# A change to a kernel

A Trainium2 kernel in Tile. Each change is traced through the code before it is run; then its result is given, and at the end why.

## The inputs

From the reference program:

~~~python
D_MODEL = 1024
BATCH = 1
SEQ = 2048
DEPTH = 1
DEC_BATCH = 8
DEC_SEQ = 1
PAST_LEN = 512
PAGE_SIZE = 128
D_MIX = D_MODEL
D_ATT = D_MIX // 2
D_CHK = D_MIX - D_ATT
HEAD_DIM = 64
N_HEADS = D_ATT // HEAD_DIM
CHUNK = 128
CH_GROUP = 128
N_GROUPS = D_CHK // CH_GROUP
Q_BLOCK = 128
EPS = 1e-6
SCALE = HEAD_DIM ** -0.5
SPLIT_IDX = (D_ATT, 2 * D_ATT, 3 * D_ATT, 3 * D_ATT + N_HEADS, 4 * D_ATT + N_HEADS,
             4 * D_ATT + N_HEADS + D_CHK, 4 * D_ATT + N_HEADS + 2 * D_CHK)
D_IN = 4 * D_ATT + N_HEADS + 3 * D_CHK
kernel_name = 'hymba_fox_chunk_gmlp_decode_step'
_drawn_inputs = setup_inputs
def setup_inputs(seed: int = 0) -> dict:
    key = jax.random.key(seed)
    ks = jax.random.split(key, 16)
    f32 = jnp.float32
    n_pages = PAST_LEN // PAGE_SIZE
    n_used = DEC_BATCH * n_pages
    n_phys = n_used + (n_used + 3) // 4
    nrm = jax.random.normal
    x_prompt = nrm(ks[0], (BATCH, SEQ, D_MODEL), f32)
    x_sample = nrm(ks[1], (DEC_BATCH, DEC_SEQ, D_MODEL), f32)
    cache_k = nrm(ks[2], (DEPTH, n_phys, PAGE_SIZE, N_HEADS, HEAD_DIM), f32)
    cache_v = nrm(ks[3], (DEPTH, n_phys, PAGE_SIZE, N_HEADS, HEAD_DIM), f32)
    cache_logf = jax.nn.log_sigmoid(3.0 + nrm(ks[4], (DEPTH, n_phys, PAGE_SIZE, N_HEADS), f32))
    page_table = jax.random.permutation(ks[5], n_phys)[:n_used].reshape(DEC_BATCH, n_pages).astype(jnp.int32)
    g_norm = 1.0 + 0.02 * nrm(ks[6], (DEPTH, D_MODEL), f32)
    w_in = nrm(ks[7], (DEPTH, D_MODEL, D_IN), f32) * D_MODEL ** -0.5
    b_f = 3.0 + 0.5 * nrm(ks[8], (DEPTH, N_HEADS), f32)
    g_q = 1.0 + 0.02 * nrm(ks[9], (DEPTH, HEAD_DIM), f32)
    g_k = 1.0 + 0.02 * nrm(ks[10], (DEPTH, HEAD_DIM), f32)
    g_v = 1.0 + 0.02 * nrm(ks[11], (DEPTH, D_CHK), f32)
    w_s = nrm(ks[12], (DEPTH, N_GROUPS, CHUNK, CHUNK), f32) * CHUNK ** -0.5
    b_s = 1.0 + 0.1 * nrm(ks[13], (DEPTH, N_GROUPS, CHUNK), f32)
    w_out = nrm(ks[14], (DEPTH, D_MIX, D_MODEL), f32) * D_MIX ** -0.5
    return {'x_prompt': x_prompt, 'x_sample': x_sample, 'cache_k': cache_k, 'cache_v': cache_v,
            'cache_logf': cache_logf, 'page_table': page_table, 'g_norm': g_norm, 'w_in': w_in,
            'b_f': b_f, 'g_q': g_q, 'g_k': g_k, 'g_v': g_v, 'w_s': w_s, 'b_s': b_s, 'w_out': w_out}
def setup_inputs(seed=0):
    import zlib
    import numpy as np
    out = dict(_drawn_inputs(seed))
    spreads = {}
    factors = {'cache_logf': 3.08, 'g_norm': 2.721, 'g_q': 25.047, 'g_v': 7.463}
    for name, (base, spread) in spreads.items():
        noise = np.random.default_rng([zlib.crc32(name.encode()), seed]).standard_normal(out[name].shape)
        drawn = base * np.exp(spread * noise) if base else spread * noise
        out[name] = __import__('jax').numpy.asarray(drawn.astype(out[name].dtype))
    for name, factor in factors.items():
        out[name] = (out[name] * factor).astype(out[name].dtype)
    return out
~~~

## The kernel

This version passes the check below. Parts that the changes do not touch are left out, as marked.

~~~python
from contextlib import ExitStack
from itertools import chain
import concourse.bass as bass
import concourse.tile as tile
from concourse import bass_utils, mybir
from concourse.masks import make_identity
from concourse._compat import with_exitstack
F32 = mybir.dt.float32
F32R = mybir.dt.float32r
BF16 = mybir.dt.bfloat16
I32 = mybir.dt.int32
AF = mybir.ActivationFunctionType
# ... lines 13 to 16 left out
P = 128
SEQ = 2048
D = 1024
KT = D // P
NT = SEQ // P
NH = 8
HD = 64
NG = 4
EPS = 1e-6
SCALE = HD ** -0.5
BIG = 1e30
DB = 8
NPG = 4
D_IN = 3592
# ... lines 31 to 53 stand in the diff
PAIRS = (14,)
KSTART = 8
PACE = 800.0
SSTART = 10000.0
NBET = 2
GLAG = 2500.0
RLAG = 2800.0
LAG2 = [0.0] * 14 + [1500.0, 6000.0]
TLAG = 1300.0
TLAG0 = 1300.0
ACLAG = 5000.0
@with_exitstack
def hymba_step(ctx, tc, x_prompt, x_sample, cache_k, cache_v, cache_logf, page_table, g_norm, w_in,
# ... lines 67 to 72 left out
    xs = x_sample.rearrange("b s d -> (b s) d")
    w = w_in[0]
    wo = w_out[0]
# ... lines 76 to 87 left out
    const = ctx.enter_context(tc.tile_pool(name="const", bufs=1))
    big = ctx.enter_context(tc.tile_pool(name="big", bufs=16))
    med = ctx.enter_context(tc.tile_pool(name="med", bufs=11))
    wk = ctx.enter_context(tc.tile_pool(name="wk", bufs=WK))
    sm = ctx.enter_context(tc.tile_pool(name="sm", bufs=12))
    dr = ctx.enter_context(tc.tile_pool(name="dr", bufs=1, space=DRAM))
    cnt = [0]
    def tname(t):
        cnt[0] += 1
        return f"{t}_{cnt[0]}"
    def s8(dt=F32, t="s8"):
        return big.tile([P, 2048], dt, tag="s8", name=tname(t))
    def s4(dt=F32, t="s4"):
        return med.tile([P, D], dt, tag="s4", name=tname(t))
    def raw2():
        return med.tile([P, 512], F32, tag="raw", bufs=3, name=tname("raw"))
    def s2(dt=F32, t="s2"):
        return wk.tile([P, 512], dt, tag="t2", name=tname(t))
    def small(n):
        return sm.tile([P, 8], F32, tag="sm", name=tname("sm"))[:, :n]
    pool_of = {}
    def bank(tag, n=512):
        pool, bufs = pool_of[tag]
        return pool.tile([P, n], F32, tag=tag, bufs=bufs, name=tname(tag))
    class Pe:
        clock = 0.0
        waiting = []
        given = 0
        decode, side, steps = 1e12, 1e12, None
    def pe(ns):
        Pe.clock += ns
    def later(ns, fn):
        Pe.given += 1
        Pe.waiting.append((Pe.clock + ns, Pe.given, fn))
        Pe.waiting.sort(key=lambda w_: w_[:2])
    def pump(all_=False):
        while Pe.waiting and (all_ or Pe.waiting[0][0] <= Pe.clock):
            Pe.waiting.pop(0)[2]()
        if not all_ and Pe.clock >= Pe.side:
            m = next(mgen)
            mdone[0] += m
# ... lines 129 to 134 stand in the diff
    def transpose(out, in_, idn):
        nc.tensor.transpose(out, in_, idn)
        pe(109)
    ctx.enter_context(tc.manual_schedule(engines={mybir.EngineType.PE}))
    zero1 = const.tile([P, 1], F32, name="zero1")
    nc.vector.memset(zero1, 0.0)
    nc.scalar.activation(sm.tile([P, 8], F32, tag="sm", name="junk0")[:, :1], zero1, AF.Square, bias=zero1)
    ident = const.tile([P, P], F32, name="ident")
    make_identity(nc, ident)
    identb = const.tile([P, P], BF16, name="identb")
    nc.vector.tensor_copy(identb, ident)
    maskf = s2(t="maskf")[:, :P]
# ... lines 147 to 151 left out
    maskg = s2(t="maskg")[:, :P]
# ... lines 153 to 159 left out
    gT = const.tile([P, KT], F32, name="gT")
# ... lines 161 to 163 left out
    gvT = const.tile([P, NG], F32, name="gvT")
    bsb = const.tile([P, NG, P], F32, name="bsb")
    w00 = const.tile([DB, NG], F32, name="w00")
    fz_all = const.tile([P, NT, NH], F32, name="fz_all")
    last = const.tile([NH, 4], F32, name="last")
    wst = s4(F32R, "wst").rearrange("s (g t) -> s g t", g=NG)
    hTs = const.tile([P, KT, 40], F32R, name="hTs")
# ... lines 171 to 174 left out
    mT = dr.tile([512, SEQ], F32, name="mT")
    zT = dr.tile([512, SEQ], F32, name="zT")
# ... lines 177 to 183 left out
    tiny = dr.tile([3, DB, NH], F32, name="tiny")
# ... lines 185 to 189 left out
    def split(hi, lo, src, eng):
        if eng == "act":
            nc.scalar.copy(hi, src)
        elif eng == "dve":
            nc.vector.tensor_copy(hi, src)
        else:
            nc.gpsimd.tensor_scalar(hi, src, 1.0, 0.0, op0=ALU.mult, op1=ALU.add)
        nc.vector.tensor_tensor(lo, src, hi.bitcast(F32), op=ALU.subtract)
# ... lines 198 to 202 left out
        nc.vector.scalar_tensor_tensor(lo, src, g, hi.bitcast(F32), op0=ALU.mult, op1=ALU.subtract)
# ... lines 204 to 224 left out
    def load_unit(segs, raws=None, between=None):
        n = sum(m for _, m in segs)
        out = []
        for k in range(KT):
            if k % 2 == 0:
                hi, lo = (s4(F32R, t)[:, :2 * n].rearrange("p (k f) -> p k f", k=2) for t in ("wh", "wl"))
            raw = (raws[k] if raws else raw2())[:, :n]
# ... lines 232 to 241 left out
    def norm_tile(xa, xv, rows=P):
# ... lines 243 to 258 left out
    def turn_tile(i, hv):
# ... lines 260 to 263 left out
        for b in range(2):
            hi, lo = hT[c][b]
            pt = bank("tp")
# ... lines 267 to 272 left out
    def turn_sample(hv):
        pt = bank("tp")
# ... lines 275 to 287 left out
    def tok_products(unit, n, i):
        t = slice((i % 4) * P, (i % 4 + 1) * P)
        po = bank("acc")
        for k in range(KT):
            wh, wl = unit[k]
            hi, lo = (a[:, k % 4, t] for a in hT[i // 4][k // 4])
# ... lines 294 to 312 left out
    def norm_factors(src, n, width, rows=P):
        sq = s2(t="sq")[:rows, :n * width]
        nc.scalar.activation(sq, src, AF.Square, bias=zero1[:rows])
        ss = small(n)[:rows]
        nc.vector.tensor_reduce(ss, sq.rearrange("p (n d) -> p n d", n=n), axis=AX.X, op=ALU.add)
        return rstd_of(ss, n, rows, 1.0 / width)
    def scaled(src, r, n, width, rows=P):
        o = s2(t="nrm")[:rows]
        ov = o[:, :n * width].rearrange("p (n d) -> p n d", n=n)
        nc.vector.tensor_tensor(ov, src.rearrange("p (n d) -> p n d", n=n),
                                r.unsqueeze(2).to_broadcast([rows, n, width]), op=ALU.mult)
        return o, ov
    def mul_g(ov, a, b, gap, width, rows=P):
        nc.vector.tensor_tensor(ov[:, a:b], ov[:, a:b], gap.unsqueeze(1).to_broadcast([rows, b - a, width]),
                                op=ALU.mult)
    def qkv_tile(u, unit, i):
        po = yield from tok_products(unit, 392 if u == 3 else 384, i)
        t0 = i * P
# ... lines 331 to 335 left out
        if m:
# ... lines 337 to 339 left out
            def scale():
# ... lines 341 to 347 left out
                def turn():
                    pt = bank("tp")
                    for j in range(m // 2):
                        transpose(pt[:, j * P:(j + 1) * P], o[:, j * P:(j + 1) * P], ident)
                    hi, lo = s2(F32R, "qkh")[:, :cols], s2(F32R, "qkl")[:, :cols]
                    split(hi, lo, pt[:, :cols], "act")
                    for src, dst in ((hi, qk_hi), (lo, qk_lo)):
                        nc.sync.dma_start(dst[f0:f0 + cols, t0:t0 + P].rearrange("(j p) t -> p j t", p=P),
                                          src.rearrange("p (j t) -> p j t", t=P).bitcast(F32))
# ... lines 357 to 368 left out
    def gv_tile(unit, i):
        po = yield from tok_products(unit, 512, i)
        r = norm_factors(po, NG, P)
        hi, lo = s2(F32R, "gvh"), s2(F32R, "gvl")
        def scale():
            o, _ = scaled(po, r, NG, P)
            split(hi, lo, o, "act")
        def mix():
            mx = s2(t="mx")
            mx3 = mx.rearrange("c (g t) -> c g t", g=NG)
            for b in range(2):
# ... lines 380 to 384 left out
                for g2 in range(2):
                    g = 2 * b + g2
                    nc.vector.scalar_tensor_tensor(mx3[:, g], pm[:, g2, :P], gvT[:, g:g + 1], bsb[:, g],
                                                   op0=ALU.mult, op1=ALU.add)
                    nc.vector.scalar_tensor_tensor(mx3[:, g], pm[:, g2, P:], gvT[:, g:g + 1], mx3[:, g],
                                                   op0=ALU.mult, op1=ALU.add)
            nc.sync.dma_start(mixT[:, i * P:(i + 1) * P].rearrange("(g c) t -> c g t", c=P), mx3)
        later(RLAG, scale)
        later(LAG + LAG2[i], mix)
    def feat_steps(po, unit, f0, cp):
        for k in range(KT):
            wh, wl = unit[k]
            a, b = wh[:, f0:f0 + P], wl[:, f0:f0 + P]
            hi, lo = (t[:, k % 4] for t in hT[cp][k // 4])
            mm(po, a, hi, k == 0, False, 216)
            mm(po, a, lo, False, False, 216)
            mm(po, b, hi, False, k == KT - 1, 216)
            yield 648
    def twice_silu(po):
        th, sz = s2(t="th"), s2(t="sz")
        nc.scalar.activation(th, po, AF.Tanh, bias=zero1, scale=0.5)
        nc.vector.scalar_tensor_tensor(sz, th, 1.0, po, op0=ALU.add, op1=ALU.mult)
# ... lines 407 to 409 left out
    def u_steps(unit, f0, f, cp, tag, mx):
        nc.sync.dma_start(mx, cols_of(mixT, f, cp))
        po = bank(tag)
        yield from feat_steps(po, unit, f0, cp)
        nc.vector.scalar_tensor_tensor(mx, mx, 0.5, po, op0=ALU.mult, op1=ALU.mult)
    def zc_steps(unit, f0, f, cp, tag, mx):
        po = bank(tag)
        yield from feat_steps(po, unit, f0, cp)
        sz = twice_silu(po)
        nc.gpsimd.tensor_tensor(mx, mx, sz, op=ALU.mult)
        nc.sync.dma_start(cols_of(mT, f, cp), mx)
    def za_steps(unit, f0, f, cp, tag):
        po = bank(tag)
        yield from feat_steps(po, unit, f0, cp)
        nc.sync.dma_start(cols_of(zT, f, cp), twice_silu(po))
    def gates():
        ones8 = s2(t="ones8")[:NH]
        nc.vector.memset(ones8, 1.0)
        for r in range(2, 4):
            for b in range(4):
                nc.sync.dma_start(kx[:, r, b * 512:(b + 1) * 512], ones8)
        lf = s2(t="lf")[:, :NT * NH]
        lf3 = lf.rearrange("p (n h) -> p n h", h=NH)
        steps = log_sigmoid(lf, fz_all.rearrange("p n h -> p (n h)"), P, NT * NH, lambda n: s2(t="lsig")[:, :n])
        def step():
            if next(steps, 1) is None:
                later(GLAG, step)
# ... lines 437 to 456 stand in the diff
    am_s = dr.tile([B, D], F32, name="am_s")
    z_s = dr.tile([B, 512], F32, name="z_s")
    o_s = dr.tile([B, NPG, NH * 576], F32, name="o_s")
    def silu2(z):
        th = s2(t="th")[:B]
        nc.scalar.activation(th, z, AF.Tanh, bias=zero1[:B], scale=0.5)
        nc.vector.scalar_tensor_tensor(th, th, 1.0, z, op0=ALU.add, op1=ALU.mult)
        return th
    def from_ps(o, n=512):
        t = s2(t="ps")[:B, :n]
# ... lines 467 to 487 stand in the diff
        for (gi, o) in ((0, OQ), (1, OK)):
            src = from_ps(o)
            yield 5000
            r = norm_factors(src, NH, HD, rows=B)
            yield 3000
            t, ov = scaled(src, r, NH, HD, rows=B)
            mul_g(ov, 0, NH, gqk[:B, gi], HD, rows=B)
            qk.append(t)
        qn, kn = qk
# ... lines 497 to 499 left out
        t = s2(t="qk")[:B]
        nc.vector.tensor_tensor(t, qn, kn, op=ALU.mult)
        sself = small(NH)[:B]
        nc.vector.tensor_reduce(sself, t.rearrange("p (n d) -> p n d", n=NH), axis=AX.X, op=ALU.add)
        fz2 = small(NH)[:B]
        nc.sync.dma_start(fz2, p_s[:, OF:OF + NH])
        yield 3000
        nc.sync.dma_start(tiny[1], sself)
        nc.vector.tensor_tensor(fz2, fz2, bfb[:B], op=ALU.add)
        lf2 = small(NH)[:B]
        for _ in log_sigmoid(lf2, fz2, B, NH, small):
# ... lines 511 to 513 left out
        nc.sync.dma_start(tiny[0], lf2)
    dmas = [None, None]
    def page_loads(b, gs, jobs):
        prev = dmas.pop(0)
        for g in gs:
            at = pt_sb[0:1, b * NPG + g:b * NPG + g + 1]
            with (tc.issue_after(prev.ins) if prev is not None else ExitStack()):
                reg = nc.sync.value_load(at, min_val=0, max_val=n_phys - 1)
            for src, dst in jobs:
                ins = nc.sync.dma_start(dst(g), src[bass.ds(reg, 1)].rearrange("o p f -> (o p) f"))
        dmas.append(ins)
    def gates_and_scores(t):
        return (t[:, i * NPG * BH:(i + 1) * NPG * BH].rearrange("p (n m) -> p n m", n=NPG) for i in range(2))
    def decode_scores():
        keep = s2(t="keep")
        lfp, sc = gates_and_scores(keep)
        for b in range(B):
            hs = slice(b * NH, (b + 1) * NH)
            qb = s2(t="qb")
            nc.sync.dma_start(qb, q_s[b].partition_broadcast(P))
            for g in range(NPG):
                kb = s2(t="kb")
                page_loads(b, (g,), [(ck, lambda g: kb), (clf, lambda g: lfp[:, g, hs])])
                nc.gpsimd.tensor_tensor(kb, kb, qb, op=ALU.mult)
                nc.vector.tensor_reduce(sc[:, g, hs], kb.rearrange("p (n d) -> p n d", n=NH), axis=AX.X, op=ALU.add)
                yield DEC[0]
        nc.sync.dma_start(kept, keep)
    def decode_attention():
        keep = s8(t="keep")
        nc.sync.dma_start(keep[:, :512], kept)
# ... lines 544 to 550 stand in the diff
        for g in range(NPG):
            transpose(pt[:BH, g * P:(g + 1) * P], lfp[:, g], ident)
        nc.scalar.copy(lfT, pt[:BH])
        nc.vector.tensor_tensor_scan(cc, one, lfT, 0.0, op0=ALU.mult, op1=ALU.add)
        pt = bank("tp")
        for g in range(NPG):
# ... lines 557 to 571 stand in the diff
        nc.vector.tensor_tensor(own[:, 7:8], own[:, 4:5], own[:, 6:7], op=ALU.mult)
        nc.sync.dma_start(tiny[2].rearrange("b (h o) -> (b h) o", o=1), own[:, 7:8])
        yield DEC[1]
        pt = bank("tp")
        for g in range(NPG):
            transpose(pt[:, g * BH:(g + 1) * BH], lg[:, g * P:(g + 1) * P], ident[:BH, :BH])
        nc.scalar.copy(prT[:, :, :BH], pt[:, :NPG * BH].rearrange("p (n m) -> p n m", n=NPG))
        for b in range(B):
            hs = slice(b * NH, (b + 1) * NH)
            vb = s8(t="vb").rearrange("p (g f) -> p g f", g=NPG)
            page_loads(b, range(NPG), [(cv, lambda g: vb[:, g])])
            def summed(b=b, vb=vb):
                po = bank("tp")
                for g in range(NPG):
                    mm(po[g * 32:(g + 1) * 32], prT[:, g, b * NH:b * NH + 32], vb[:, g], True, True, 216)
                t = s2(t="ob")
                nc.scalar.copy(t, po)
                for g in range(NPG):
                    nc.sync.dma_start(o_s[b, g, :NH * 512].rearrange("(n f) -> n f", n=NH), t[g * 32:g * 32 + NH])
            later(DEC[3], summed)
            yield DEC[2]
    def decode_out():
        am = s4(t="am")[:B]
        a2 = am[:, :512]
# ... lines 596 to 613 stand in the diff
        p3 = pt[:, :KT * B].rearrange("p (k t) -> p k t", k=KT)
# ... lines 615 to 622 stand in the diff
            for k in range(KT):
                wh, wl = wo_hl[k, f]
                mm(po[:40], amT[:, k], wh, k == 0, False, 216)
                mm(po[:40], amT[:, k], wl, False, k == KT - 1, 216)
            t = s2(t="so")[:B]
            nc.scalar.copy(t, po[32:32 + B])
            nc.vector.tensor_tensor(t, t, po[:B], op=ALU.add)
# ... lines 630 to 650 stand in the diff
            units.append(nxt)
            if n + 1 < len(jobs):
                nxt = fill_weights(jobs[n + 1][0])
# ... lines 654 to 659 stand in the diff
                elif n % 3 == 1:
                    mxs[cp] = s2(t="mxu")
                    yield from u_steps(unit, 0, f, cp, "fl", mxs[cp])
# ... lines 663 to 668 stand in the diff
            yield 0
            yield from zc_steps(units[1], 0, f, cp, "fl", mx)
            if cp == 3:
                break
            yield 0
            while "k1" not in heads.get(NH - 1, {}):
                yield -1
            load_out_weights(0)
    def fillers():
        yield from filler()
        load_out_weights(1)
        yield from out_tiles()
    fgen = fillers()
    debt, hold = [0.0], [0.0]
    def fill(ns):
        debt[0] += ns
        while debt[0] > 0 and Pe.clock >= hold[0]:
            got = next(fgen, None)
            if got is None or got < 0:
                debt[0] = 0.0
                return
            if got == 0:
                hold[0] = Pe.clock + FGAP
            debt[0] -= got
    def load_keys(h):
        k2 = s8(F32R, "k2")
# ... lines 695 to 698 left out
    def load_values(hd):
        k1 = s8(F32R, "k1")
# ... lines 701 to 704 left out
        vst = s4(t="vst").rearrange("p (n e) -> p n e", e=HD)
        nc.sync.dma_start(vst, v_st[h])
        hd.update(k1=k1, vst=vst)
# ... lines 708 to 712 left out
    def load_queries(h, c):
        while (h, c) not in shifted:
            if next(mgen, None) is None:
                pump(all_=True)
        t = s4(F32R, "q2")
        a, cs = h * HD, slice(c * 512, (c + 1) * 512)
        nc.sync.dma_start(t[:HD, :512].bitcast(F32), qk_hi[a:a + HD, cs])
        nc.sync.dma_start(t[HD:, :512].bitcast(F32), qk_hi[a:a + HD, cs])
        nc.sync.dma_start(t[:HD, 512:].bitcast(F32), qk_lo[a:a + HD, cs])
        nc.sync.dma_start(t[HD:HD + 2, 512:].bitcast(F32), kx[h, 2:4, cs])
        nc.sync.dma_start(t[HD + 2:HD + 4, 512:].bitcast(F32), mrow[h, :, cs])
        return t
    def load_hi(h, c):
        t = s4(F32R, "q1")
        a, cs = h * HD, slice(c * 1024, (c + 1) * 1024)
        nc.sync.dma_start(t[:HD].bitcast(F32), qk_hi[a:a + HD, cs])
        nc.sync.dma_start(t[HD:HD + 2].bitcast(F32), kx[h, 2:4, cs])
        return t
    def maxima(hd):
        h = hd["h"]
        nxt = load_hi(h, 0)
        for c in range(2):
            q = nxt
            if c == 0:
                nxt = load_hi(h, 1)
            for i in range(8 * c, 8 * c + 8):
# ... lines 739 to 741 left out
                for n, (c0, m) in enumerate(cut):
                    sp = bank("tp")[:, :m]
# ... lines 744 to 753 left out
    def shifts(h, c, part):
        mx = sm.tile([P, 2, 4], F32R, tag="mx", bufs=2, name=tname("mx"))
        if c:
            m4 = small(4)
            nc.vector.tensor_reduce(m4, part, axis=AX.X, op=ALU.min)
        else:
            m4 = part[:, :, 0]
        nc.vector.tensor_scalar(mx[:, 0], m4, -1.0, None, op0=ALU.mult)
        nc.vector.scalar_tensor_tensor(mx[:, 1], m4, -1.0, mx[:, 0].bitcast(F32), op0=ALU.mult, op1=ALU.subtract)
        def turn():
            shifted.add((h, c))
            pt = bank("tp")
            transpose(pt[:8, :P], mx.rearrange("p r n -> p (r n)").bitcast(F32), ident)
            t = s2(t="mt")[:8, :P]
# ... lines 768 to 774 stand in the diff
            avq.pop(0)()
    due = {}
    nt = [0]
    qload = {}
    def flush(slot, fn=None):
        if slot in due and fn in (None, due[slot]):
            due.pop(slot)()
    def values(hd):
        h = hd["h"]
        for at, c in enumerate(QCS):
            q = qload.pop((h, c))
            acc = accs[at % 2]
            st = {}
            for kt in range(4 * c + 4):
                if kt == 4 * c + 4 - QLEAD:
# ... lines 790 to 792 left out
                n0 = max(0, kt - 4 * c) * P
                ns = max(512 - n0, 256) * 0.422
                sp = bank("sc")
                ks = slice(kt * P, (kt + 1) * P)
                mm(sp[:, n0:], hd["k1"][:, ks], q[:, n0:512], True, False, ns)
                if kt >= 4 * c:
                    mm(sp[:, n0:n0 + P], identb, maskb[:, 1], False, False, 56)
                mm(sp[:, n0:], hd["k2"][:HD + 4, ks], q[:HD + 4, 512 + n0:], False, True, ns)
                if kt == 0:
                    flush(at % 2)
# ... lines 803 to 818 stand in the diff
                    av, fin = st["av"], kt == 4 * c + 3
                    e = kt % 2
                    mm(av[e * HD:(e + 1) * HD, n0:], hd["vst"][:, kt], p[:, n0:], kt < 2, kt >= 4 * c + 2,
                       (512 - n0) * 0.844)
                    if fin:
                        t = s2(t="at")
                        nc.scalar.copy(t[:HD], av[HD:])
                        nc.vector.tensor_tensor(t[:HD], t[:HD], av[:HD], op=ALU.add)
                        nc.sync.dma_start(aT[h * HD:(h + 1) * HD, c * 512:(c + 1) * 512], t[:HD])
                        def add_up():
                            pt = bank("tp")
                            for j in range(4):
                                transpose(pt[:, j * P:(j + 1) * P], acc[:, j * P:(j + 1) * P], ident)
                            rs = small(4)
                            nc.vector.tensor_reduce(rs, pt.rearrange("p (j k) -> p j k", j=4), axis=AX.X, op=ALU.add)
                            nc.vector.reciprocal(rs, rs)
                            def done():
                                pt = bank("tp")
                                transpose(pt[:4, :P], rs, ident)
                                t = s2(t="rt")[:4, :P]
                                nc.scalar.copy(t, pt[:4, :P])
                                nc.sync.dma_start(rT[h, c * 512:(c + 1) * 512].rearrange("(n p) -> n p", p=P), t)
                                if h == NH - 1:
                                    finished[0] += 1
                                    for i in range(OFIRST if finished[0] == 1 else 0):
                                        prepare(i)
                            later(2000, done)
                        due[at % 2] = add_up
                        later(ACLAG, lambda: flush(at % 2, add_up))
                avq.append(step)
                if kt % AVB == AVB - 1 or kt == 4 * c + 3:
                    run_av(0)
                yield 2 * ns + (512 - n0) * 0.844
    MT = 17408 * 0.422
    VT = 17408 * 0.422 * 4
    heads = {}
    def all_maxima():
        for h in range(NH):
            yield from maxima(heads[h])
            if h + 1 < NH:
# ... lines 859 to 895 stand in the diff
            for n, k in enumerate(KORDER):
                wh, wl = wo_hl[k, f]
                mm(po, hi[:, k], wh, n == 0, False, 216)
                mm(po, hi[:, k], wl, False, False, 216)
                mm(po, lo[:, k], wh, False, n == KT - 1, 216)
                yield 648
            nc.vector.tensor_tensor(xy[:, fs], xy[:, fs], po, op=ALU.add)
            if i == NT - 1:
                nc.scalar.dma_start(y[i * P:(i + 1) * P, fs], xy[:, fs])
        if i < NT - 1:
            nc.scalar.dma_start(y[i * P:(i + 1) * P], xy)
    finished = [0]
    ins = {}
    def prepare(i):
        if i < NT and i not in ins and finished[0] > i // 4:
# ... lines 911 to 935 stand in the diff
            [(OGV, 512)], [(OU, 256), (OZC, 256)], [(OU + 256, 256), (OZC + 256, 256)], [(OZA, 512)]]
    WID = [sum(m for _, m in s) for s in SEGS]
    order = [3, 0, 1, 2, 4, 5, 6, 7]
    with ExitStack() as p1:
        psa = p1.enter_context(tc.tile_pool(name="psa", bufs=2, space=PSUM, reuse_waits="tile"))
        pool_of.update(acc=(psa, 4), tp=(psa, 2), pm=(psa, 2))
        normd = {0: norm_prompt(0)}
        raws = [s8(t="wraw") for _ in range(2)]
        units = {order[0]: load_unit(SEGS[order[0]], [raws[k // 4][:, (k % 4) * 512:(k % 4 + 1) * 512]
                                                      for k in range(KT)],
                                     lambda: turn_tile(0, normd.pop(0)))}
        normd[1] = norm_prompt(1)
        nc.sync.dma_start(pt_sb, page_table.rearrange("b n -> (b n)").unsqueeze(0))
        nc.sync.dma_start(gqk[:, 0], g_q[0].partition_broadcast(P))
        nc.sync.dma_start(gqk[:, 1], g_k[0].partition_broadcast(P))
        nc.vector.tensor_scalar(gqk[:, 0], gqk[:, 0], -SCALE, None, op0=ALU.mult)
        nc.sync.dma_start(bfb, b_f[0].partition_broadcast(P))
        nc.sync.dma_start(gvT, g_v[0].rearrange("(g c) -> c g", g=NG), allow_slow_non_contiguous=True)
# ... lines 954 to 956 left out
        wsr = s2(t="wsr")
        wsr3 = wsr.rearrange("t (g s) -> t g s", g=NG)
        nc.gpsimd.dma_start(wsr3, w_s[0].rearrange("g t s -> t g s"))
        nc.gpsimd.affine_select(wsr3, wsr3, pattern=[[0, NG], [-1, P]], compare_op=ALU.is_ge, fill=0.0,
                                base=0, channel_multiplier=1)
        def mix_weights():
            wsp = bank("tp")
            for g in range(NG):
                transpose(wsp[:, g * P:(g + 1) * P], wsr[:, g * P:(g + 1) * P], ident)
            wsp3 = wsp.rearrange("s (g t) -> s g t", g=NG)
            split(wst[:, :, :P], wst[:, :, P:], wsp3, "act")
        for pos, u in enumerate(order):
            unit = units.pop(u)
            nxt = order[pos + 1] if pos + 1 < len(order) else None
            group = []
            if u <= 4:
                for i in range(NT):
                    if pos == 0:
                        if i + 2 < NT:
                            normd[i + 2] = norm_prompt(i + 2)
                        if i + 1 == NT - 1:
                            pump(all_=True)
                            turn_tile(i + 1, normd.pop(i + 1))
                        elif i + 1 < NT - 1:
                            later(TLAG if i else TLAG0, lambda i=i: turn_tile(i + 1, normd.pop(i + 1)))
                        if i == 2:
                            mix_weights()
                            sample = norm_tile(xs, s4(t="xt")[:DB], DB)
                            later(20000, lambda: turn_sample(sample))
                    group.append(qkv_tile(u, unit, i) if u <= 3 else gv_tile(unit, i))
                    if i == NT - 2:
                        group.insert(0, sample_products(unit, WID[u], SEGS[u]))
                    if u == 4 and i == KSTART:
                        Pe.decode, Pe.steps = Pe.clock, chain(decode_qk(), decode_scores())
# ... lines 991 to 993 left out
                    if i == (NT - 2 if pos == 0 else 7):
                        units[nxt] = load_unit(SEGS[nxt])
                if u == 3:
                    gates()
            else:
                for cp in range(NCP):
                    for f in range(2):
                        if u < 7:
                            mx = s2(t="mxu")
                            of = 2 * (u - 5) + f
                            group = [u_steps(unit, f * P, of, cp, "acc", mx),
                                     zc_steps(unit, 256 + f * P, of, cp, "acc", mx)]
                        else:
                            group = [za_steps(unit, g * P, g, cp, "acc") for g in (2 * f, 2 * f + 1)]
                        if cp == NCP - 1 and f == 1:
                            group.insert(0, sample_products(unit, WID[u], SEGS[u]))
                        together(*group)
# ... lines 1011 to 1016 stand in the diff
        for _ in Pe.steps:
            pass
        pump(all_=True)
    psb = ctx.enter_context(tc.tile_pool(name="psb", bufs=1, space=PSUM, reuse_waits="tile"))
    pool_of.update(sc=(psb, NSC), tp=(psb, NTP), av=(psb, NAV), fl=(psb, 1))
    ring = []
# ... lines 1023 to 1028 stand in the diff
        mdone[0] += c
        fill(c * PRE)
        pump()
    qload[0, QCS[0]] = load_queries(0, QCS[0])
    for h in range(NH):
# ... lines 1034 to 1043 stand in the diff
            pump()
            while mdone[0] / MT < min(h + vdone / VT + AHEAD, NH):
                m = next(mgen, None)
                if m is None:
                    mdone[0] = NH * MT
                    break
                mdone[0] += m
                fill(m * (FILL if h < NH - 1 else FILL7))
                pump()
    run_av(0)
    pump(all_=True)
    hold[0] = 0.0
    last_phase[0] = True
    for _ in fgen:
# ... lines 1058 to 1063 left out
def kernel(**inputs):
# ... lines 1065 to 1067 left out
    from concourse import mybir as _mybir
    from concourse.bass_utils import run_bass_kernel_spmd as _run
    nc = _bacc.Bacc("TRN2", target_bir_lowering=False, num_devices=1)
    arrays, args = {}, []
    for name in _INS:
        a = _np.ascontiguousarray(inputs[name])
        arrays[f"in_{name}_dram"] = a
        args.append(nc.dram_tensor(f"in_{name}_dram", a.shape, _mybir.dt.from_np(a.dtype), kind="ExternalInput").ap())
    for i, (shape, dtype) in enumerate(_OUTS):
        dt = _mybir.dt.from_np(_np.dtype(dtype))
        args.append(nc.dram_tensor(f"out_{i}_dram", shape, dt, kind="ExternalOutput").ap())
# ... lines 1079 to 1082 left out
~~~

## The check

Each version is built for the chip and then run in the instruction-level simulator with its race detector on. The run must end, and the outputs must be finite and agree with the reference within bounds. A version can fail by a data race, a semaphore race, a deadlock, NaN or inf, wrong values, a read of memory that it has not written, or a refusal by the build. The simulator fills memory that was never written with NaN and refuses most reads of bytes that still belong to an earlier tile. Tile gives a tile its slot at its first write; tiles of one tag take their slots in the order in which the code first writes them, while other ready work may be reordered; a deadlock over slots is found when the kernel is built. The race detector takes semaphore waits and drains, with what follows from them, as order. Queue order serves between TensorE's matmuls and transposes, except in the row-tile case below; on another engine it does not order a compute instruction's write after an earlier compute instruction's read, whatever the distance. It also counts as data races, when nothing orders them, two engines on one PSUM bank and 32-partition quadrant, reads included; two matmuls from different row tiles of one tiling mode into one bank and quadrant; and two Pool instructions in which different Q7 cores both read or both write the same 16 partitions, the cores being counted from each operand's start partition. A wait on an engine's compute instruction covers its earlier compute instructions. Most reads of SBUF or PSUM bytes last written under another tensor's name are refused, padding included.

## Change 1, to the kernel above

~~~diff
--- before.py
+++ after.py
@@ -31,23 +31,28 @@
 OQ, OK, OV, OF = 0, 512, 1024, 1536
 OZA, OU, OGV, OZC = 1544, 2056, 2568, 3080
 NCP = 2
-FILL = 0.41
-FILL7 = 0.42
+FILL = 0.47
+FILL7 = 0.95
+FLAG = 7000.0
+WOLAG = 8000.0
+WOSTEP = 2500.0
+OLAG = 11000.0
+SLAG = 3000.0
 LAG = 6400.0
 AVB = 8
-WK = 10
+WK = 11
 FGAP = 1500.0
 NSC = 2
 NTP = 3
 NAV = 2
 QCS = (0, 1, 2, 3)
-DSUM = 4
 AHEAD = 0.6
 QLEAD = 3
 PRE = 1.2
 DEC = (3300, 15000, 26000, 14000)
-DSTART = 2
-OAHEAD = 2
+DSTART = 1
+DGATE = 6000.0
+OAHEAD = 3
 KORDER = (4, 5, 6, 7, 0, 1, 2, 3)
 WOENG = ('act',)
 OFIRST = 1
@@ -129,6 +134,9 @@
             Pe.side = Pe.clock + PACE if mdone[0] < AHEAD * MT else 1e12
         if not all_ and Pe.clock >= Pe.decode:
             Pe.decode = Pe.clock + (next(Pe.steps, None) or 1e12)
+    def until(ready):
+        while not ready():
+            Pe.waiting.pop(0)[2]()
     def mm(out, lhsT, rhs, start, stop, ns):
         nc.tensor.matmul(out, lhsT, rhs, start=start, stop=stop)
         pe(ns)
@@ -437,20 +445,23 @@
             else:
                 nc.sync.dma_start(lf_out.rearrange("(n p) h -> p n h", p=P), lf3, allow_slow_non_contiguous=True)
                 later(3000, turn)
-        def turn():
-            for b in range(4):
-                pt = bank("tp")
-                for j in range(4):
-                    transpose(pt[:NH, j * P:(j + 1) * P], lf3[:, 4 * b + j], ident)
-                lT, cs = s2(t="lT")[:NH], s2(t="cs")[:NH]
-                nc.scalar.copy(lT, pt[:NH])
-                nc.vector.tensor_tensor_scan(cs, ones8, lT, 0.0 if b == 0 else last[:, b - 1:b],
-                                             op0=ALU.mult, op1=ALU.add)
-                nc.vector.tensor_copy(last[:, b:b + 1], cs[:, 511:512])
+        def turn(b=0):
+            pt = bank("tp")
+            for j in range(4):
+                transpose(pt[:NH, j * P:(j + 1) * P], lf3[:, 4 * b + j], ident)
+            lT, cs = s2(t="lT")[:NH], s2(t="cs")[:NH]
+            nc.scalar.copy(lT, pt[:NH])
+            nc.vector.tensor_tensor_scan(cs, ones8, lT, 0.0 if b == 0 else last[:, b - 1:b],
+                                         op0=ALU.mult, op1=ALU.add)
+            nc.vector.tensor_copy(last[:, b:b + 1], cs[:, 511:512])
+            def parts():
                 ch, cl = s2(F32R, "ch")[:NH], s2(F32R, "cl")[:NH]
                 split(ch, cl, cs, "act")
                 for r, t in enumerate((ch, cl)):
                     nc.sync.dma_start(kx[:, r, b * 512:(b + 1) * 512], t.bitcast(F32))
+                if b < 3:
+                    turn(b + 1)
+            later(GLAG, parts)
         later(GLAG, step)
     B = DB
     BH = DB * NH
@@ -467,21 +478,28 @@
         nc.sync.dma_start(t, p_s[:, o:o + n])
         return t
     def decode_gate():
+        gvb = s2(t="gvb")[:B]
         gvp = from_ps(OGV)
-        gvn, _ = scaled(gvp, norm_factors(gvp, NG, P, rows=B), NG, P, rows=B)
-        gvb = s2(t="gvb")[:B]
         nc.sync.dma_start(gvb, g_v[0].partition_broadcast(B))
+        yield DGATE
+        r = norm_factors(gvp, NG, P, rows=B)
+        yield DGATE
+        gvn, _ = scaled(gvp, r, NG, P, rows=B)
         nc.vector.tensor_tensor(gvn, gvn, gvb, op=ALU.mult)
         nc.sync.dma_start(gvs_out, gvn)
+        u_, zc_ = from_ps(OU), from_ps(OZC)
         m2 = s2(t="m2")[:B]
         m3 = m2.rearrange("p (g c) -> p g c", g=NG)
         nc.vector.tensor_tensor(m3, gvn.rearrange("p (g c) -> p g c", g=NG),
                                 w00.unsqueeze(2).to_broadcast([B, NG, P]), op=ALU.mult)
         nc.vector.tensor_tensor(m3, m3, bsb[:B, :, 0:1].to_broadcast([B, NG, P]), op=ALU.add)
-        nc.vector.scalar_tensor_tensor(m2, m2, 0.5, from_ps(OU), op0=ALU.mult, op1=ALU.mult)
-        nc.vector.tensor_tensor(m2, m2, silu2(from_ps(OZC)), op=ALU.mult)
+        yield DGATE
+        nc.vector.scalar_tensor_tensor(m2, m2, 0.5, u_, op0=ALU.mult, op1=ALU.mult)
+        nc.vector.tensor_tensor(m2, m2, silu2(zc_), op=ALU.mult)
         nc.sync.dma_start(am_s[:, 512:], m2)
-        nc.sync.dma_start(z_s, silu2(from_ps(OZA)))
+        za_ = from_ps(OZA)
+        yield DGATE
+        nc.sync.dma_start(z_s, silu2(za_))
     def decode_qk():
         nc.sync.dma_start(vs_out, p_s[:, OV:OV + 512])
         qk = []
@@ -544,7 +562,10 @@
         lfp, sc = gates_and_scores(keep)
         prT = keep[:, 512:896].rearrange("p (n m) -> p n m", n=NPG)
         nc.vector.memset(prT[:, :, BH:], 0.0)
-        yield 5000
+        own = small(8)[:BH]
+        nc.sync.dma_start(own[:, 0:1], tiny[0].rearrange("b (h o) -> (b h) o", o=1))
+        nc.sync.dma_start(own[:, 1:2], tiny[1].rearrange("b (h o) -> (b h) o", o=1))
+        yield 8000
         one, lfT, cc = (s2(t=t)[:BH] for t in ("one", "lfT", "cc"))
         nc.vector.memset(one, 1.0)
         pt = bank("tp")
@@ -557,15 +578,14 @@
             transpose(pt[:BH, g * P:(g + 1) * P], sc[:, g], ident)
         lg = s2(t="lg")[:BH]
         nc.vector.tensor_tensor(lg, cc, pt[:BH], op=ALU.add)
-        own = small(8)[:BH]
-        nc.sync.dma_start(own[:, 0:1], tiny[0].rearrange("b (h o) -> (b h) o", o=1))
-        nc.sync.dma_start(own[:, 1:2], tiny[1].rearrange("b (h o) -> (b h) o", o=1))
         nc.vector.tensor_tensor(own[:, 0:1], own[:, 0:1], own[:, 1:2], op=ALU.add)
         nc.vector.tensor_tensor(own[:, 0:1], own[:, 0:1], cc[:, 511:512], op=ALU.add)
         nc.vector.tensor_reduce(own[:, 2:3], lg, axis=AX.X, op=ALU.min)
         nc.vector.tensor_tensor(own[:, 2:3], own[:, 2:3], own[:, 0:1], op=ALU.min)
+        yield DGATE
         nc.scalar.activation(lg, lg, AF.Exp, bias=own[:, 2:3], scale=-1.0, accum_out=own[:, 3:4])
         nc.scalar.activation(own[:, 4:5], own[:, 0:1], AF.Exp, bias=own[:, 2:3], scale=-1.0)
+        yield DGATE
         nc.vector.tensor_tensor(own[:, 5:6], own[:, 3:4], own[:, 4:5], op=ALU.add)
         nc.vector.reciprocal(own[:, 6:7], own[:, 5:6])
         nc.vector.tensor_scalar(lg, lg, own[:, 6:7], None, op0=ALU.mult)
@@ -596,18 +616,22 @@
         nc.sync.dma_start(am[:, 512:], am_s[:, 512:])
         prs = small(NH)[:B]
         nc.sync.dma_start(prs, tiny[2])
-        nc.vector.tensor_tensor(a2.rearrange("p (n d) -> p n d", n=NH),
-                                from_ps(OV).rearrange("p (n d) -> p n d", n=NH),
-                                prs.unsqueeze(2).to_broadcast([B, NH, HD]), op=ALU.mult)
+        v_ = from_ps(OV)
         o4, ob, zb = s8(t="o4")[:B], s2(t="ob")[:B], s2(t="zb")[:B]
         nc.sync.dma_start(o4.rearrange("b (g n d) -> b g n d", g=NPG, n=NH),
                           o_s.rearrange("b g (n x) -> b g n x", n=NH)[:, :, :, :HD])
+        nc.sync.dma_start(zb, z_s)
+        xys = s4(t="xys")[:B]
+        nc.sync.dma_start(xys, xs)
+        yield
+        nc.vector.tensor_tensor(a2.rearrange("p (n d) -> p n d", n=NH), v_.rearrange("p (n d) -> p n d", n=NH),
+                                prs.unsqueeze(2).to_broadcast([B, NH, HD]), op=ALU.mult)
         nc.vector.tensor_reduce(ob, o4.rearrange("b (g f) -> b f g", g=NPG), axis=AX.X, op=ALU.add)
-        nc.sync.dma_start(zb, z_s)
         nc.vector.tensor_tensor(a2, a2, ob, op=ALU.add)
         nc.vector.scalar_tensor_tensor(a2, a2, 0.5, zb, op0=ALU.mult, op1=ALU.mult)
-        return am
-    def out_sample(am):
+        yield
+        yield from out_sample(am, xys)
+    def out_sample(am, xys):
         pt = bank("tp")
         for k in range(KT):
             transpose(pt[:, k * B:(k + 1) * B], am[:, k * P:(k + 1) * P], ident[:B, :B])
@@ -615,8 +639,6 @@
         amT = s2(F32R, "amTs")[:, :KT * 40].rearrange("p (k t) -> p k t", k=KT)
         nc.vector.memset(amT.bitcast(F32), 0.0)
         split(amT[:, :, 0:B], amT[:, :, 32:32 + B], p3, "act")
-        xys = s4(t="xys")[:B]
-        nc.sync.dma_start(xys, xs)
         yield
         for f in range(2):
             po = bank("sc")
@@ -630,21 +652,26 @@
             xf = xys[:, f * 512:(f + 1) * 512]
             nc.vector.tensor_tensor(xf, t, xf, op=ALU.add)
         nc.sync.dma_start(ys, xys)
-    def fill_weights(o):
-        hi, lo = (s4(F32R, t).rearrange("p (k f) -> p k f", k=KT) for t in ("fh", "fl"))
-        for half in range(2):
-            raw = raw2().rearrange("p (k f) -> p k f", k=4)
-            nc.sync.dma_start(raw, w[half * 512:(half + 1) * 512, o:o + P].rearrange("(k p) f -> p k f", p=P))
+    def fill_weights(o, pair=None):
+        hi, lo = (t.rearrange("p (k f) -> p k f", k=KT) for t in pair or (s4(F32R, "fh"), s4(F32R, "fl")))
+        got = []
+        def halves(half, raw):
             for k in range(4):
                 kk = 4 * half + k
                 nc.gpsimd.tensor_scalar(raw[:, k], raw[:, k], gT[:, kk:kk + 1], 0.0, op0=ALU.mult, op1=ALU.add)
             sl = slice(4 * half, 4 * half + 4)
             nc.gpsimd.tensor_scalar(hi[:, sl], raw, 1.0, 0.0, op0=ALU.mult, op1=ALU.add)
             nc.gpsimd.tensor_tensor(lo[:, sl], raw, hi[:, sl].bitcast(F32), op=ALU.subtract)
-        return [(hi[:, k], lo[:, k]) for k in range(KT)]
+            got.extend((hi[:, k], lo[:, k]) for k in range(4 * half, 4 * half + 4))
+        for half in range(2):
+            raw = raw2().rearrange("p (k f) -> p k f", k=4)
+            nc.sync.dma_start(raw, w[half * 512:(half + 1) * 512, o:o + P].rearrange("(k p) f -> p k f", p=P))
+            later(FLAG * (1 + half), lambda half=half, raw=raw: halves(half, raw))
+        return got
+    first = []
     def filler():
         jobs = [(o + f * P, f) for f in range(4) for o in (OZA, OU, OZC)] if NCP < 4 else []
-        nxt = fill_weights(jobs[0][0]) if jobs else None
+        nxt = first.pop()
         mxs = {}
         units = []
         for n, (o, f) in enumerate(jobs):
@@ -654,6 +681,7 @@
             if n + 2 >= len(jobs):
                 continue
             unit = units.pop()
+            until(lambda: len(unit) == KT)
             for cp in range(NCP, 4):
                 if n % 3 == 0:
                     yield from za_steps(unit, 0, f, cp, "fl")
@@ -663,6 +691,7 @@
                 else:
                     yield from zc_steps(unit, 0, f, cp, "fl", mxs.pop(cp))
                 yield 0
+        until(lambda: len(units[0]) == len(units[1]) == KT)
         for cp in range(NCP, 4):
             mx = s2(t="mxu")
             yield from u_steps(units[0], 0, f, cp, "fl", mx)
@@ -768,7 +797,7 @@
             nc.scalar.copy(t, pt[:8, :P])
             for r in range(2):
                 nc.sync.dma_start(mrow[h, r, c * 512:(c + 1) * 512].rearrange("(n p) -> n p", p=P), t[4 * r:4 * r + 4])
-        later(1500, turn)
+        later(SLAG, turn)
     avq = []
     def run_av(keep):
         while len(avq) > keep:
@@ -803,16 +832,21 @@
                 p = ring[nt[0] % len(ring)]
                 nt[0] += 1
                 nc.scalar.activation(p[:, n0:], sp[:, n0:], AF.Exp, bias=zero1, scale=-1.0)
-                if kt == 0:
+                if kt == 0 or kt == 2 and c:
                     p0 = p
                 elif kt == 1:
                     if n0:
                         nc.gpsimd.memset(p[:, :n0], 0.0)
                         n0 = 0
                     nc.gpsimd.tensor_tensor(acc, p0, p, op=ALU.add)
+                elif kt == 3 and c:
+                    nc.vector.tensor_tensor(accd, p0, p, op=ALU.add)
+                elif kt % 4 == 3 and kt < 4 * c:
+                    nc.vector.tensor_tensor(accd, accd, p, op=ALU.add)
                 else:
-                    eng = nc.vector if kt % DSUM == DSUM - 1 else nc.gpsimd
-                    eng.tensor_tensor(acc[:, n0:], acc[:, n0:], p[:, n0:], op=ALU.add)
+                    nc.gpsimd.tensor_tensor(acc[:, n0:], acc[:, n0:], p[:, n0:], op=ALU.add)
+                    if kt == 4 * c + 1:
+                        nc.gpsimd.tensor_tensor(acc, acc, accd, op=ALU.add)
                 def step(kt=kt, p=p, n0=n0, acc=acc, c=c, st=st, at=at):
                     if kt == 0:
                         st["av"] = bank("av")
@@ -859,37 +893,46 @@
                 load_values(heads[h + 1])
     wo_hl = {}
     def load_out_weights(f):
-        for n, k in enumerate(KORDER):
+        tiles = []
+        def load(n, k):
             if n % 2 == 0:
-                t = s8(F32R, "wo")
+                tiles.append(s8(F32R, "wo"))
+            t = tiles[-1]
             hi, lo = (t[:, (2 * (n % 2) + r) * 512:(2 * (n % 2) + r + 1) * 512] for r in range(2))
             raw = raw2()
             nc.sync.dma_start(raw, wo[k * P:(k + 1) * P, f * 512:(f + 1) * 512])
-            split(hi, lo, raw, WOENG[n % len(WOENG)])
-            wo_hl[k, f] = hi, lo
+            def parts():
+                split(hi, lo, raw, WOENG[n % len(WOENG)])
+                wo_hl[k, f] = hi, lo
+            later(WOLAG, parts)
+        for n, k in enumerate(KORDER):
+            later(n * WOSTEP, lambda n=n, k=k: load(n, k))
     def rows_of(t, t0):
         return t[:, t0:t0 + P].rearrange("(k p) t -> p k t", p=P)
     def out_inputs(i):
         t0 = i * P
-        az = s4(t="az")
+        az, xy = s4(t="az"), s4(t="xy")
         a4, z4 = (az[:, b * 512:(b + 1) * 512].rearrange("p (k t) -> p k t", k=4) for b in range(2))
         m4, r4 = (s2(t=t).rearrange("p (k t) -> p k t", k=4) for t in ("m4", "r4"))
+        nc.sync.dma_start(m4, rows_of(mT, t0))
+        nc.sync.dma_start(z4, rows_of(zT, t0))
         nc.sync.dma_start(a4, rows_of(aT, t0))
-        nc.sync.dma_start(z4, rows_of(zT, t0))
-        nc.sync.dma_start(m4, rows_of(mT, t0))
         rv = rT[:, t0:t0 + P].rearrange("(k o) t -> o k t", o=2)
         for o in range(2):
             nc.sync.dma_start(r4[o * HD:(o + 1) * HD], rv[o].partition_broadcast(HD))
-        nc.gpsimd.tensor_tensor(z4, z4, r4, op=ALU.mult)
-        nc.vector.scalar_tensor_tensor(a4, a4, 0.5, z4, op0=ALU.mult, op1=ALU.mult)
-        am = s8(F32R, "am")
-        hi, lo = (am[:, r * D:(r + 1) * D].rearrange("p (k t) -> p k t", k=KT) for r in range(2))
-        split(hi[:, 4:], lo[:, 4:], m4, "act")
-        split(hi[:, :4], lo[:, :4], a4, "act")
-        return hi, lo
-    def out_products(i, hi, lo, tags):
-        xy = s4(t="xy")
-        nc.sync.dma_start(xy, x[i * P:(i + 1) * P])
+        nc.sync.dma_start(xy, x[t0:t0 + P])
+        got = {}
+        def parts():
+            nc.gpsimd.tensor_tensor(z4, z4, r4, op=ALU.mult)
+            am = s8(F32R, "am")
+            hi, lo = (am[:, r * D:(r + 1) * D].rearrange("p (k t) -> p k t", k=KT) for r in range(2))
+            split(hi[:, 4:], lo[:, 4:], m4, "act")
+            nc.vector.scalar_tensor_tensor(a4, a4, 0.5, z4, op0=ALU.mult, op1=ALU.mult)
+            split(hi[:, :4], lo[:, :4], a4, "act")
+            got.update(hi=hi, lo=lo, xy=xy)
+        later(OLAG, parts)
+        return got
+    def out_products(i, hi, lo, xy, tags):
         for f in range(2):
             fs = slice(f * 512, (f + 1) * 512)
             po = bank(tags[f])
@@ -911,25 +954,24 @@
             ins[i] = out_inputs(i)
     last_phase = [False]
     def out_tiles():
-        am = gs = None
+        gs = None
         for i in range(NT):
-            prepare(i)
-            while i not in ins :
-                yield -1
+            while i not in ins or not ins[i] or len(wo_hl) < 2 * KT:
                 prepare(i)
+                if last_phase[0]:
+                    Pe.waiting.pop(0)[2]()
+                else:
+                    yield -1
             for n in range(1, OAHEAD + 1):
                 prepare(i + n)
-            if i == 9:
+            if i == 8:
                 for _ in Pe.steps:
                     pass
                 pump(all_=True)
-                am = decode_out()
-            if i == 10:
-                gs = out_sample(am)
-                next(gs)
-            yield from out_products(i, *ins.pop(i), ("sc", "av") if last_phase[0] else ("fl", "fl"))
-            if i == 10:
+                gs = decode_out()
+            if gs is not None and i < 12:
                 next(gs, None)
+            yield from out_products(i, **ins.pop(i), tags=("sc", "av") if last_phase[0] else ("fl", "fl"))
     mgen = all_maxima()
     mdone = [0.0]
     SEGS = [[(0, 384)], [(384, 384)], [(768, 384)], [(1152, 392)],
@@ -1011,6 +1053,8 @@
                     if u == 7 and cp == 0:
                         heads[0] = load_keys(0)
                         load_values(heads[0])
+                        fw = s8(F32R, "fw")
+                        first.append(fill_weights(OZA, (fw[:, :D], fw[:, D:])))
                         Pe.side = Pe.clock + SSTART
                     if cp == 0 and nxt is not None:
                         units[nxt] = load_unit(SEGS[nxt])
@@ -1023,6 +1067,7 @@
     for t in [s8(t="p"), s8(t="p"), s4(t="p")]:
         ring += [t[:, a:a + 512] for a in range(0, t.shape[1], 512)]
     accs = [s2(t="acc") for _ in range(2)]
+    accd = s2(t="accd")
     Pe.side = 1e12
     while mdone[0] < AHEAD * MT:
         c = next(mgen)
@@ -1034,10 +1079,8 @@
         if h + 1 < NH:
             heads[h + 1] = load_keys(h + 1)
         vdone = 0.0
-        if h == DSTART - 1:
-            decode_gate()
         if h == DSTART:
-            Pe.decode, Pe.steps = Pe.clock, decode_attention()
+            Pe.decode, Pe.steps = Pe.clock, chain(decode_gate(), decode_attention())
         for c in values(heads[h]):
             vdone += c
             fill(c * (FILL if h < NH - 1 else FILL7))
~~~

### Trace

1. Hunks in order.
- Constants: fill rates, lags, `WK` 10→11, `DSTART` 2→1, `OAHEAD` 2→3; `DSUM` goes.
- `until` pops `Pe.waiting`.
- `gates`: `turn(b)` chains through `parts`.
- `decode_gate` becomes a generator on tag t2.
- `decode_attention`: `own` (tag sm) loads earlier, yields are added.
- `decode_out`/`out_sample` become one generator.
- `fill_weights` defers `halves`; the first job sits in s8 `fw`.
- `SLAG`; the new sum `accd` (t2).
- `load_out_weights` and `out_inputs` are deferred; `xy` is loaded with the inputs.
- `out_tiles` waits for non-empty inputs and 16 `wo_hl` entries.
- The main loop chains gate and attention.

2. Space. big is 16·8192 = 131072, med 11·4096 = 45056, raw 3·2048 = 6144, t2 11·2048 = 22528: 204800 bytes. The Trainium skill gives about 208 KiB usable per partition, leaving about 8,000. Printed constants: `ident` 512, `identb` 256, `bsb` 2048, `fz_all` 512, `hTs` 1280, then `gT`, `gvT`, `w00`, `last`, `zero1`, each padded to 32, at 160; 4768. `sm` is 384 and `mx` 64. That is 5216, leaving about 2,800 for `gqk`, `maskb`, `bfb` and `pt_sb`. `gqk` at [P,2,64] fp32 is 512 and a two-block bf16 `maskb` 512. Some declarations are left out, so the sum is not complete, but printed uses fit.

3. Denominator sums. c=0: kt 0 sets `p0`, kt 1 writes `acc`, kt 2 and 3 reach `else` because `c` is 0; `accd` is never read. c=1: kt 0,1 into `acc`; kt 2 sets `p0`; kt 3 writes `accd = p0 + p`, full width since 3 < 4; kt 4 adds to `acc`; kt 5 adds `p[:, n0:]` and then `accd`; kt 7 fails `kt < 4 * c` and goes to `acc`. c=3: 3 starts `accd`, 7 and 11 add, 13 merges, 15 goes to `acc`. Every kt counts once.

4. Is `accd` read unwritten or overwritten early? Every c≥1 writes it whole at kt 3 before the merge at 4c+1. The next write, on VectorE, follows the GpSimd read of the earlier merge; both go through one tile, so Tile places the semaphore. All GpSimd operands of `acc` start at partition 0, so each Q7 core reads its own 16 partitions.

5. Does `acc` finish before `add_up`? `add_up` is made in the last `step`, run after the kt = 4c+3 code. Reuse of the slot calls `flush(at % 2)` at kt 0, before the write at kt 1. The order holds.

6. `gates`. `turn(0)` is called by `later(3000, turn)` with its default; `parts` closes over that call's `b` and `cs`, writes `kx` and calls `turn(b + 1)` up to 3. It is started at u=3, first in `order`; `load_keys(0)` comes at u=7, far more than the chain's lags later.

7. `decode_gate`. `p_s` columns are written by `sample_products` in phase one. Held over yields: `gvb`,`gvp`; then `m2`,`u_`,`zc_`; then `za_`. At most three t2 slots plus two `acc` and one `accd`: six of eleven, leaving room for two `mxu` and transients. `am_s` and `z_s` are written here and read only after `for _ in Pe.steps` at i=8.

8. `own`. The loads of `tiny[0]`, `tiny[1]` move up; `decode_qk`, which writes them, was drained in phase one. Columns 2 to 7 are each written before being read. One sm slot of 12 is held longer.

9. s8 slots. `hT[c][b]`, hi and lo, makes 16 tiles. After u=7, cp=0 chunk 0 frees four: `k2`, `k1`, `fw` take three. After cp=1 four more: two ring tiles, two keys, total seven of eight. At h=1: keys 4, ring 2, `keep` 1, `vb` 1 = 8. Is `fw` still live then? Its job is two products of 5184 ns; `PRE` gives about 5289 and h=0 at least about 0.47·29386 = 13800, while `keep` comes four `DGATE`s into h=1. It has gone.

10. Later s8: `load_out_weights(0)` comes after cp=2, when `hT[2]` is dead: keys 4, ring 2, `hT[3]` 4, `wo` 4, `keep`, `vb` = 16. In h=7 keys are 2, ring 2, `wo` 8, `am` 4 = 16. `o4` at i=8 may be a seventeenth. Does that close a cycle? `o4` waits for the `am` of tile 8, released by `out_products(8)`, whose operands were loaded before; nothing in it needs `o4`, first needed by PE at i=10. It is a delay.

11. s4 slots, 11. With a burst `prepare(1..3)`: ring 1, `vst` 1, `q2` 2, `xy` 0 to 3 four, `az` three = 11. `q1` tiles end at vdone 0.4, and the burst needs at least `OLAG` after `prepare(0)`, near 0.59. Tight but full, not over. During filler: fh/fl 4, ring 1, `vst` 2, `q2` 2, `q1` 2 = 11. If `prepare(0)` meets leftover fh/fl and `q1`, its loads wait for matmuls whose operands were issued earlier; no printed line makes those wait on `az`.

12. t2 in the burst: m4 and r4 for three tiles are 6, plus 3 sums, 9 of 11, with two for `at`, `rt`. Their release is `parts`, on GpSimd, VectorE and ScalarE, independent of PE.

13. raw has 3 slots; `WOLAG/WOSTEP` leaves about four wanted. The fourth load waits for a `split` whose raw already landed and whose `wo` slot is free by step 10. No cycle.

14. Python order. `until` pops only while `halves` are pending, so the list is non-empty; the callbacks never resume `fgen`. In `load`, `tiles[-1]` is right because n runs in time order, and `hi`, `lo`, `raw` are local. In the last phase `Pe.waiting.pop(0)` runs only while loads or `parts` are queued. `ins` holds hi, lo, xy, matching `out_products(i, **..., tags=)`.

15. `decode_out` advances at i = 8, 9, 10, 11: loads, sums, transposes, products; `i < 12` gives four, ending with `ys`. `prepare` of tiles 8 and up comes only from `out_tiles`, after `filler` writes `mT` and `zT`.

16. Weighing: the sums, generators and closures close. The riskiest new access is the shared `accd`, closed by the full write at kt 3 and the merge at 4c+1. What remains is slot pressure (s4 at exactly 11, s8 at 16), which would show as a build deadlock; no cycle was found. The forecast is a pass.

Verdict before the run: it passes the check (chance of passing: 73 in 100).

### Result

The version passed the check.

## Why change 1 passed

A near version deadlocked:

~~~text
DeadlockException: Deadlock detected!
Tile q1_991_5978 (needed by I-5979, InstDMACopy from kernel.py::757) is waiting for a slot of tag 's4' of pool 'med' (bufs=11); all of that tag's slots are held by fh_985_5916, fl_986_5917, vst_984_5914, wh_930_5463, wh_934_5473, wh_938_5483, wh_942_5493, wl_931_5464, wl_935_5474, wl_939_5484, wl_943_5494.
Tile raw_1128_6562 (needed by I-6563, InstDMACopy from kernel.py::668) is waiting for a slot of tag 'raw' of pool 'med' (bufs=3); all of that tag's slots are held by raw_1037_6166, raw_1038_6168, raw_1127_6560.
If the tiles on a line above must be live at the same time, raise bufs= for their tag or give some of them another tag.
[cut]
~~~

From that version to this one:

~~~diff
--- before.py
+++ after.py
@@ -653,6 +653,6 @@
             nc.vector.tensor_tensor(xf, t, xf, op=ALU.add)
         nc.sync.dma_start(ys, xys)
-    def fill_weights(o):
-        hi, lo = (s4(F32R, t).rearrange("p (k f) -> p k f", k=KT) for t in ("fh", "fl"))
+    def fill_weights(o, pair=None):
+        hi, lo = (t.rearrange("p (k f) -> p k f", k=KT) for t in pair or (s4(F32R, "fh"), s4(F32R, "fl")))
         got = []
         def halves(half, raw):
@@ -1054,5 +1054,6 @@
                         heads[0] = load_keys(0)
                         load_values(heads[0])
-                        first.append(fill_weights(OZA))
+                        fw = s8(F32R, "fw")
+                        first.append(fill_weights(OZA, (fw[:, :D], fw[:, D:])))
                         Pe.side = Pe.clock + SSTART
                     if cp == 0 and nxt is not None:
~~~

The tightest place is tag `s4` while unit 7 runs. `load_unit` takes two tiles per pair of `k`, so unit 7 holds four `wh` and four `wl`. `load_values(heads[0])` adds one `vst`, and `Pe.side = Pe.clock + SSTART` starts the maxima, whose `load_hi` takes two `q1` before cp 1 has ended. That is 8 + 1 + 2 = 11, exactly `bufs=11`.

The change moves the first filler weights into this window. What keeps it right is `fw = s8(F32R, "fw")`, passed as `(fw[:, :D], fw[:, D:])`: both halves sit in one `s8` tile, and `s4` gains nothing.

The near version called `fill_weights(OZA)`, which took `fh` and `fl` from `s4`. `halves` first writes them after `FLAG` 7000, before the maxima at `SSTART` 10000. The message lists the eleven holders: `fh_985_5916`, `fl_986_5917`, one `vst`, four `wh`, four `wl`; `q1_991_5978` gets none. The cycle is likely this: PE order is manual, the maxima matmuls needing `q1` precede the rest of unit 7, and only those later matmuls free `wh` and `wl`; `fh` and `fl` wait for the filler, later still. The `raw` line, a load in `fill_weights`, is likely a consequence. The rule, slots freed only by a tile's last use, here matmul reads behind a fixed PE order, comes from the code and the message.

On a chip. No chip run of this version is shown, and a pass in the simulator leaves that open.

The trace in hindsight. No step's conclusion is false, but one figure in step 9 is: "`PRE` gives about 5289" is only a ceiling, because the side maxima in unit 7 already raise `mdone[0]` in `pump` and the `PRE` loop fills only what is left of `AHEAD * MT`. The h=0 fill of at least about 13800 alone covers the job's two products of 5184, so the step's conclusion stands. The forecast rests on partly the right ground. Step 9 placed `fw` in `s8` and found room, but step 11 counted `s4` only for the burst and the filler, not for unit 7, where 8 weights, one `vst` and two `q1` also make 11. Step 16 then ranked `accd` as the riskiest access, though its mention of slot pressure as the remaining risk was apt. Step 9's sixteen `hT` tiles rest on left-out lines, as does the rest of step 2's sum. Step 13's "raw already landed" is a guess. The pass settles the open doubts of steps 2, 10, 11 and 13: the build found space and no slot cycle.

To carry over. When a prefetch is moved into an earlier phase, recount its pool tag with every tile live in that phase, including those that side work takes, and check whether the tiles that must free a slot are read only later in the fixed PE order.
